# A change to a kernel

A Trainium2 kernel in raw Bass. Each change is traced through the code before it is run; then its result is given, and at the end why.

## The inputs

From the reference program:

~~~python
D_MODEL = 1024
BATCH = 1
SEQ = 256
DEPTH = 2
GRID_W = 64
CTX_LEN = 256
N_MOD = 9
D_FF = 2816
EPS = 1e-6
ROPE_BASE = 10000.0
RET_WIDTH = D_MODEL // 2
RET_HEADS = 4
RET_HEAD_DIM = RET_WIDTH // RET_HEADS
RET_CHUNK = 128
S5_WIDTH = D_MODEL - RET_WIDTH
S5_GROUP = 16
S5_GROUPS = S5_WIDTH // S5_GROUP
S5_STATE = 64
S5_DT_MIN = 0.001
S5_DT_MAX = 0.1
AB_IN_WIDTH = 4 * RET_WIDTH + S5_WIDTH
NA_HEADS = 16
NA_HEAD_DIM = D_MODEL // NA_HEADS
NA_KH_MAX = 8
NA_KW = 16
NA_QBLOCK_W = 16
NA_KSPAN_W = 2 * NA_KW
NEG_INF = -1e30
kernel_name = "hybrid_retention_s5_natten_macaron_dit"
~~~

The reference program's inputs, by name, type and shape:

~~~text
x: float32 [1, 256, 1024]
c: float32 [1, 1024]
ctx: float32 [1, 256, 1024]
c_ctx: float32 [1024]
w_mod: float32 [2, 1024, 9216]
b_mod: float32 [2, 9216]
norm_g: float32 [2, 3, 1024]
ffn_w1: float32 [2, 2, 1024, 5632]
ffn_w2: float32 [2, 2, 2816, 1024]
w_in_ab: float32 [1, 1024, 2560]
w_out_ab: float32 [1, 1024, 1024]
ret_decay_logit: float32 [1, 2, 4]
s5_lam_re: float32 [1, 2, 32, 64]
s5_lam_im: float32 [1, 2, 32, 64]
s5_log_dt: float32 [1, 2, 32]
s5_b_re: float32 [1, 2, 32, 64, 16]
s5_b_im: float32 [1, 2, 32, 64, 16]
s5_c_re: float32 [1, 2, 32, 16, 64]
s5_c_im: float32 [1, 2, 32, 16, 64]
s5_d: float32 [1, 512]
s5_glu_w: float32 [1, 512, 512]
s5_glu_b: float32 [1, 512]
na_w_qkv: float32 [1, 1024, 3072]
na_w_o: float32 [1, 1024, 1024]
na_rpb: float32 [1, 16, 15, 31]
final_g: float32 [1024]
~~~

## The kernel

This version passes the check below. Parts that the changes do not touch are left out, as marked.

~~~python
from contextlib import ExitStack
import numpy as np
import concourse.bass as bass
from concourse import mybir
F32 = mybir.dt.float32
F32R = mybir.dt.float32r
ALU = mybir.AluOpType
ACT = mybir.ActivationFunctionType
AX = mybir.AxisListType
P = 128
D = 1024
KT = D // P
NCTX = 256
NLAT = 256
T = NCTX + NLAT
# ... lines 16 to 35 left out
BASE, SIZE, ORDER = {}, {}, []
_n = 0
for _name, _count in SEGMENTS:
    BASE[_name], SIZE[_name] = _n, _count
    ORDER.append(_name)
    _n += _count
TILES = _n
MOD_BESIDE = {"ffn0.up0": (8, 2, 1, 5), "ffn0.down0": (18, 1, 0, 4), "ffn0.up1": (22, 2, 0, 5),
              "ffn1.up0": (32, 2, 1, 5), "ffn1.down0": (42, 1, 0, 4), "ffn1.up1": (46, 2, 0, 5),
              "ffn2.up0": (56, 2, 1, 5), "ffn2.down0": (66, 1, 0, 4), "ffn2.up1": (70, 2, 0, 1)}
MOD_LOADS = {}
_at = [0, 0]
for _name in ORDER:
    if _name in MOD_BESIDE:
        MOD_LOADS[_name] = tuple(_at)
# ... lines 51 to 56 stand in the diff
MAGIC = 1.5 * 2 ** 23
LN2_HI, LN2_LO = 0.693359375, -2.12194440e-4
TWO_PI = float(np.nextafter(np.float32(2 * np.pi), np.float32(0)))
# ... lines 60 to 91 left out
def weight_tiles(x):
    tiles = np.zeros((TILES, P, 2048), np.float32)
# ... lines 94 to 102 left out
    w_in = column_tiles(x["w_in_ab"][0], 256)
    put("s5_in", w_in[8:])
    put("ret_in", w_in[:8])
    put("glu", column_tiles(x["s5_glu_w"][0], 256))
    put("ab_out", column_tiles(x["w_out_ab"][0], 256))
    qkv = column_tiles(x["na_w_qkv"][0], 256)
    for n, segment in enumerate(("na_q", "na_k", "na_v")):
        put(segment, qkv[4 * n:4 * n + 4])
    put("na_out", column_tiles(x["na_w_o"][0], 256))
    return tiles
def laid_out(x):
    out = {"tiles": weight_tiles(x)}
    out["h"] = np.concatenate([x["ctx"][0], x["x"][0]]).T.reshape(KT, P, T).transpose(1, 0, 2)
    cond = np.stack([x["c_ctx"], x["c"][0]])
    out["cond"] = np.repeat(cond.reshape(1, 2 * D), P, 0)
    out["columns"] = np.concatenate(
# ... lines 119 to 124 stand in the diff
                      .reshape(KT, P, KT, 2 * P))
    def by_state(a):
        return a.reshape(2, 16, 2, 64).transpose(2, 3, 1, 0).reshape(P, 32)
    dt = np.repeat(x["s5_log_dt"][0][:, :, None], 64, 2)
    out["s5_rows"] = np.stack([by_state(a) for a in (x["s5_lam_re"][0], x["s5_lam_im"][0], dt)], 1).reshape(P, 96)
    skip = np.zeros((32, 16, 32), np.float32)
    skip[np.arange(32), :, np.arange(32)] = x["s5_d"][0].reshape(16, 32).T
    out["s5_skip"] = skip.reshape(32, 512)
    b = np.stack([x["s5_b_re"][0], x["s5_b_im"][0]]).reshape(2, 2, 16, 2, 64, 16)
    out["s5_b"] = b.transpose(3, 4, 0, 2, 1, 5).reshape(P, 1024)
    c = np.stack([x["s5_c_re"][0], x["s5_c_im"][0]]).reshape(2, 2, 16, 2, 16, 64)
    out["s5_c"] = c.transpose(3, 5, 0, 2, 1, 4).reshape(P, 1024)
    out["decay"] = np.repeat(x["ret_decay_logit"][0].reshape(1, 8), P, 0)
    p, hd, r, c = np.ogrid[0:P, 0:NH, 0:6, 0:GRID_W]
    at = hd * RELH * RELW + (5 - p // GRID_W + r) * RELW - 48 + p % GRID_W + c
    rpb = x["na_rpb"].reshape(-1)
# ... lines 141 to 146 stand in the diff
        def sbuf(name, shape, dt=F32, scope=ctx):
            return scope.enter_context(nc.sbuf_tensor(name, shape, dt))
        const = sbuf("const", [P, C_END])
# ... lines 150 to 159 left out
        w_raw = sbuf("w_raw", [P, 2, 2048])
        w_hi = sbuf("w_hi", [P, 2, 2048], F32R)
        w_lo = sbuf("w_lo", [P, 2, 2048], F32R)
# ... lines 163 to 171 left out
        sq = sbuf("sq", [P, 2, T])
        sq_acc = sbuf("sq_acc", [P, T])
        stat = sbuf("stat", [P, 2 * 2 * 2 * (P + 1)])
        scaled = sbuf("scaled", [P, 2, T])
        normed = sbuf("normed", [P, 2, T])
# ... lines 177 to 243 left out
        const_in, ident_in, columns_in, cond_in = sem("const_in"), sem("ident_in"), sem("columns_in"), sem("cond_in")
        set_done = sem("set_done")
        cond_ready = sem("cond_ready")
        w_in = [sem("w_in0"), sem("w_in1")]
        hi_ready, lo_ready = sem("hi_ready"), sem("lo_ready")
        pe_done = sem("pe_done")
        ps_free = [sem("ps_free0"), sem("ps_free1")]
        mod_in = [sem("mod_in0"), sem("mod_in1")]
        h_in = [sem(f"h_in{n}") for n in range(KT // 2)]
        start_in = [sem(f"start_in{n}") for n in range(KT)]
        start_even, start_hi, start_lo = sem("start_even"), sem("start_hi"), sem("start_lo")
        start_product, start_copied, start_turned = sem("start_product"), sem("start_copied"), sem("start_turned")
        start_gain = sem("start_gain")
        mod_summed, mod_ready = sem("mod_summed"), sem("mod_ready")
        sil_ready, g_split = sem("sil_ready"), sem("g_split")
        sq_ready, sq_summed = sem("sq_ready"), sem("sq_summed")
        total_ready, std_ready = sem("total_ready"), sem("std_ready")
        rstd_ready, rstd_spread = sem("rstd_ready"), sem("rstd_spread")
        scaled_ready, a_hi_ready = sem("scaled_ready"), sem("a_hi_ready")
        a_ready, gain_ready = sem("a_ready"), sem("gain_ready")
        half_done, h_half, sq_part, half_summed = sem("half_done"), sem("h_half"), sem("sq_part"), sem("half_summed")
        open_hi, open_lo = sem("open_hi"), sem("open_lo")
        g_hi_ready, normed_lat = sem("g_hi_ready"), sem("normed_lat")
        dve_chain = sem("dve_chain")
        final_ready = sem("final_ready")
        s5_sem = {n: sem("s5_" + n) for n in (
# ... lines 270 to 272 left out
        ret_sem = {n: sem("ret_" + n) for n in (
            "loads", "gam_in", "qk", "swapped", "rope", "gam", "exp1", "slope", "least", "cross", "exp2", "mask", "s", "p", "o",
            "osq", "kept", "gated", "sum", "std", "rstd", "spread", "mixed", "cast", "mix", "y_split", "ymix")}
        na_sem = {n: sem("na_" + n) for n in (
# ... lines 277 to 282 stand in the diff
        FFN_AT = [slice(t0, T) for t0 in FFN_T0[:3]] + [LAST_AT]
        NORM_T0 = (0, 0, 0, 0, 0, NCTX, NCTX)
        AFTER_NORM = ("ffn0.up0", "s5_in", "ffn1.up0", "ffn2.up0", "na_k", "ffn3.up0")
        def width(segment):
            if "down" in segment:
                return BLOCKS[int(segment[-1])] * P
            return 4 * 256 if segment == "glu" else 2048
        def g_base(segment):
            return 22 * int(segment[3]) + (BLOCKS[0] if segment.endswith("1") else 0)
        def segment_of(n):
            for s in ORDER:
                if BASE[s] <= n < BASE[s] + SIZE[s]:
# ... lines 295 to 326 left out
        prob = [scaled[:, 0], scaled[:, 1], normed[:, 0], normed[:, 1]]
        decay_of = [sq[:]] + [decay[:, n] for n in range(3)]
        cross_of = [prod[:, 0:512]] + [cross[:, n] for n in range(3)]
        ahead = [scaled[:, 0], scaled[:, 1], normed[:, 0], normed[:, 1]]
        hsq = [sq[:, 0], sq[:, 1], normed[:, 0], normed[:, 1]]
# ... lines 332 to 334 left out
        def early(value, n):
            return isinstance(value, int) and value < n
        def mod_at(segment, it, slot):
            first, per, begin, count = MOD_BESIDE.get(segment, (0, 0, 0, 0))
            if slot >= per or early(it, begin):
                return None
# ... lines 341 to 346 stand in the diff
            return j // 2, j % 2, 2 * (j % 2)
        def q_(name):
# ... lines 349 to 366 left out
        def mixer_loads(sp, segment):
            if segment == "ffn0.down0":
                sp.dma_start(pt[:, 0:3, :].rearrange("p a c -> p (a c)"), i["s5_rows"]).then_inc(s5_sem["rows"], 16)
                sp.dma_start(lgam, i["decay"]).then_inc(ret_sem["gam_in"], 16)
            if segment == "ret_in":
                sp.wait_ge(pe_done, BASE["s5_in"])
                sp.dma_start(lag[:], i["lags"]).then_inc(ret_sem["loads"], 16)
                sp.wait_ge(s5_sem["b"], 2)
                sp.dma_start(skip[:].rearrange("p q c -> p (q c)"), i["s5_skip"]).then_inc(s5_sem["skip"], 16)
            if segment == "ffn1.up0":
                sp.wait_ge(ret_sem["ymix"], 4)
                sp.dma_start(cond[:].rearrange("p v c -> p (v c)"), i["cond"]).then_inc(cond_in, 16)
            if segment in BIAS_BESIDE:
                sp.wait_ge(pe_done, BASE["na_k"])
                n = 8 * BIAS_BESIDE.index(segment)
                sp.dma_start(bias[:, n:n + 8].rearrange("p h r c -> p (h r c)"), i["na_bias"][:, n * 384:(n + 8) * 384]
                             ).then_inc(na_sem["bias"], 16)
        @block.sync
        def _(sp):
            def fetch_mod(segment, it, slot):
                u = mod_at(segment, it, slot)
                if u is None:
                    return
                per, begin = MOD_BESIDE[segment][1:3]
                sp.wait_ge(mod_ready, u if per == 1 or early(it, begin + 1) else u - 1)
                src = i["w_mod"][bass.ds(u, 1)].rearrange("a p c -> (a p) c")
                sp.dma_start(mod_raw[:, slot].rearrange("p a c -> p (a c)"), src).then_inc(mod_in[slot], 16)
            def fetch_weights(n, size, slot):
                if not early(n, 2):
# ... lines 396 to 404 stand in the diff
                        fetch_weights(n + 1, width(segment), 1 - slot)
# ... lines 406 to 411 stand in the diff
            sp.dma_start(columns[:], i["columns"]).then_inc(columns_in, 16)
            for n in range(KT // 2):
                sp.dma_start(h[:, 2 * n:2 * n + 2, :].rearrange("p k t -> p (k t)"),
                             i["h"][:, 2 * n:2 * n + 2, :].rearrange("p k t -> p (k t)")).then_inc(h_in[n], 16)
            sp.dma_start(const[:, C_IDENT:C_IDENT + P], i["const"][:, C_IDENT:C_IDENT + P]).then_inc(ident_in, 16)
# ... lines 417 to 422 left out
                fetch_start(m)
            sp.dma_start(const[:, P:C_END], i["const"][:, P:C_END]).then_inc(const_in, 16)
# ... lines 425 to 430 stand in the diff
                    sp.wait_ge(mod_ready, FIRST_UNITS)
                if segment == "ffn0.down1":
# ... lines 433 to 440 stand in the diff
            for k in range(KT):
                sp.wait_ge(final_ready, k + 1)
                sp.dma_start(out[k], out_t[:, k, :]).then_inc(out_stored, 16)
# ... lines 444 to 454 stand in the diff
                def finish(it, slot):
                    act.wait_ge(pe_done, BASE[segment] + 2 * it + slot + 1)
                    nc.scalar.activation(sil[:, slot, t0:T], ps[slot][:, 0, t0:T], ACT.Silu).then_inc(sil_ready, 1)
                    act.wait_ge(ps_free[slot], BASE[segment] // 2 + it + 1)
                    g = g_hi[:, bass.ds(2 * it + slot, 1), FFN_AT[int(segment[3])]].rearrange("p a t -> p (a t)")
                    nc.scalar.activation(g, gated[:, slot, t0:T], ACT.Copy).then_inc(g_hi_ready, 1)
                def body(it, last):
                    for slot in range(2):
# ... lines 463 to 468 stand in the diff
                    finish(0, 1)
# ... lines 470 to 476 stand in the diff
                t0 = NORM_T0[k_norm]
                per = 1 if "down" in last_h_tile(k_norm) else 2
# ... lines 479 to 484 left out
                nc.scalar.activation(sq[:, slot, t0:T], h[:, bass.ds(k, 1), t0:T].rearrange("p a t -> p (a t)"),
                                     ACT.Square).then_inc(sq_ready, 1)
            def down(segment):
                nxt = segment_of(BASE[segment] + SIZE[segment])
                k_norm = NORM_BESIDE.get(segment)
                tiles = SIZE[segment]
                def step(t, slot, first=False):
                    if segment == "ab_out" and t == 0:
                        pass
                    elif not (isinstance(t, int) and t == tiles - 1):
                        split_hi(BASE[segment] + t + 1, width(segment), 1 - slot)
                    elif nxt:
                        split_hi(BASE[segment] + t + 1, width(nxt), 0)
                    if k_norm and not first:
                        if "down" in segment:
                            square(k_norm, t - 1, 1 - slot)
                        else:
# ... lines 502 to 517 stand in the diff
                        prepare(0)
                else:
                    for t in range(tiles):
                        step(t, t % 2, t == 0)
            def halved_norm(k_norm):
                n = BASE[AFTER_NORM[k_norm]]
                last = range(norm_first(k_norm), KT)
                def square_half(k, half):
# ... lines 526 to 531 left out
                    ins = nc.scalar.activation(sq[:, k % 2, b:e], h[:, k, b:e], ACT.Square)
# ... lines 533 to 542 left out
                nc.scalar.activation(warm[:], eps[:], ACT.Sqrt)
                for k in last:
                    square_half(k, 0)
# ... lines 546 to 552 stand in the diff
                    square_half(k, 1)
                high(3, 0)
                nc.scalar.activation(w_hi[:, 1, 1024:2048], w_raw[:, 1, 1024:2048], ACT.Copy).then_inc(hi_ready, 1)
# ... lines 556 to 577 left out
            def begin():
                def start_rows(m):
# ... lines 580 to 582 left out
                    nc.scalar.activation(start_row[:, m % 2, :], bank[m % 2][:, 0:2 * P], ACT.Copy).then_inc(start_copied, 1)
# ... lines 584 to 588 left out
                for n in range(KT // 2):
# ... lines 590 to 592 left out
                    nc.scalar.activation(scaled[:, n % 2, :], h[:, 2 * n, :], ACT.Square).then_inc(start_even, 1)
# ... lines 594 to 596 left out
                act.wait_ge(w_in[0], 16)
                nc.scalar.activation(w_hi[:, 0, 0:512], w_raw[:, 0, 0:512], ACT.Copy).then_inc(start_hi, 1)
                nc.scalar.activation(w_hi[:, 0, 512:2048], w_raw[:, 0, 512:2048], ACT.Copy).then_inc(hi_ready, 1)
# ... lines 600 to 627 left out
                    nc.scalar.activation(lg[2], lg[1], ACT.Ln, bias=ones[:, 0:1]).then_inc(ret_sem["exp1"], 1)
            def mixer0():
                S, R = s5_sem, ret_sem
# ... lines 631 to 638 stand in the diff
                            ins = nc.scalar.activation(
                                us[32 * s:32 * s + 32, 8 * j + q:8 * j + q + 5:4, :],
                                ps[j][32 * q:32 * q + 32, :, s::4], ACT.Copy)
                    ins.then_inc(S["us_act"], 1)
                def evacuate(j):
                    n = base + j
                    act.wait_ge(pe_done, n + 1)
                    p = ps[j % 2]
                    if j < 4:
                        nc.scalar.activation(qk[:, 2 * j:2 * j + 2, :], p[:, :, :], ACT.Copy).then_inc(R["qk"], 1)
                    elif j < 6:
                        nc.scalar.activation(vtok[:, :, (j - 4) * 256:(j - 3) * 256],
                                             p.rearrange("p a (b c) -> p (a b) c", b=2), ACT.Copy).then_inc(ps_free[j % 2], 1)
# ... lines 652 to 688 left out
                def turned(pair):
                    act.wait_ge(S["turned"], pair + 1)
                    nc.scalar.activation(vt[:, pair % 2].rearrange("p a b -> p (a b)"), bank[1 + pair % 2][:],
                                         ACT.Copy).then_inc(S["vt"], 1)
                def kernel_rows(pair):
# ... lines 694 to 697 left out
                    for s in range(4):
                        at = 224 * ql + 32 * (3 - s)
                        ins = nc.scalar.activation(kt[32 * s:32 * s + 32, b % 2, ql, :], ps_sum[0:32, at:at + P], ACT.Copy)
# ... lines 701 to 706 left out
                                                   bank[0][32 * t:32 * t + 32, q * P:(q + 1) * P], ACT.Gelu_apprx_tanh)
                    ins.then_inc(S["gelu"], 1)
                angles(0)
# ... lines 710 to 716 stand in the diff
                turned(1)
                def slopes(hd):
                    act.wait_ge(R["loads"], 16)
                    act.wait_ge(R["gam"], 2)
                    act.wait_ge(S["v" if hd == 0 else "y"], 16)
                    nc.scalar.activation(decay_of[hd][:, 0, :], lag[:], ACT.Copy, scale=lg[4][:, 4 + hd:5 + hd]).then_inc(R["slope"], 1)
# ... lines 723 to 728 left out
                def keep(hd):
                    act.wait_ge(R["o"], hd + 1)
                    nc.scalar.activation(hsq[hd], ps_sum[:], ACT.Square).then_inc(R["osq"], 1)
                    nc.scalar.activation(heads[:, hd, :], ps_sum[:], ACT.Copy).then_inc(R["kept"], 1)
                def sigmoids(j):
                    act.wait_ge(pe_done, BASE["glu"] + j + 1)
# ... lines 735 to 738 left out
                for b in range(8):
                    if b:
# ... lines 741 to 747 stand in the diff
                        turned(2 * b + 2)
                        turned(2 * b + 3)
# ... lines 750 to 780 left out
                for hd in range(4):
                    act.wait_ge(R["mixed"], hd + 1)
                    nc.scalar.activation(a_hi[:, 4 + hd, :], heads[:, hd, :], ACT.Copy).then_inc(R["cast"], 1)
                down("ab_out")
            def mixer1():
                N = na_sem
                norm(4)
                for segment in ("na_k", "na_q", "na_v"):
                    for j in range(4):
# ... lines 790 to 792 left out
                        act.wait_ge(pe_done, n + 1)
# ... lines 794 to 815 left out
                def copy_turned(j):
# ... lines 817 to 820 left out
                    nc.scalar.activation(prob_t[:, at:at + 2, :], ps[1][:, :, :], ACT.Copy).then_inc(N["copied"], 1)
                def high(tile):
                    act.wait_ge(N["o"], 4 * tile + 4)
                    nc.scalar.activation(
                        a_hi[:, tile, LAST_AT].rearrange("p (r c) -> p r c", c=GRID_W),
                        bank[tile % 2][:, 0:NLAT].rearrange("p (r c) -> p r c", c=GRID_W)[:, :, ::-1],
                        ACT.Copy).then_inc(N["hi"], 1)
# ... lines 828 to 849 left out
        def _(dve):
            chain = [0]
            def link(ins):
# ... lines 853 to 862 stand in the diff
                    c, v = n // 2, n % 2
                    if between and n == 2:
# ... lines 865 to 870 left out
                at = bass.ds(2 * u, 2)
# ... lines 872 to 882 left out
            def up(segment):
                t0 = FFN_T0[int(segment[3])]
                opens = segment in AFTER_NORM
# ... lines 886 to 889 left out
                def low(j, slot):
                    dve.wait_ge(g_hi_ready, g_base(segment) + j + 1)
                    hi, lo = [x[:, bass.ds(j, 1), FFN_AT[int(segment[3])]].rearrange("p a t -> p (a t)") for x in (g_hi, g_lo)]
                    nc.vector.tensor_tensor(lo, gated[:, slot, t0:T], hi.bitcast(F32), ALU.subtract).then_inc(g_split, 1)
                def body(it, last):
                    for slot in range(2):
                        nxt = width(segment) if not (last and slot) else width(segment_of(BASE[segment] + SIZE[segment]))
                        def between():
                            if not early(2 * it + slot, 1):
                                low(2 * it + slot - 1, 1 - slot)
# ... lines 900 to 905 stand in the diff
                    low(0, 0)
                    gating(0, 1)
                else:
# ... lines 909 to 915 stand in the diff
            def residual(n, slot, at, pair, t0, gated_by=gate):
                dve.wait_ge(pe_done, n + 1)
                for m in range(pair):
                    for half, b, e in halves(t0):
                        ins = nc.vector.scalar_tensor_tensor(
                            h[:, bass.ds(at + m, 1), b:e].rearrange("p a t -> p (a t)"),
                            ps[slot][:, m, b:e], gated_by[:, half, bass.ds(at + m, 1)],
                            h[:, bass.ds(at + m, 1), b:e].rearrange("p a t -> p (a t)"), ALU.mult, ALU.add)
                ins.then_inc(ps_free[slot], 1)
            def down(segment):
# ... lines 926 to 932 left out
                nxt = segment_of(BASE[segment] + SIZE[segment])
                def body(it, last):
                    for slot in range(2):
                        n = BASE[segment] + 2 * it + slot
                        def between():
                            if not (last and slot):
                                split_lo(n + 1, width(segment), 1 - slot)
                            elif nxt:
                                split_lo(n + 1, width(nxt), 1 - slot)
                        mod_beside(segment, it, slot, between)
                        if segment == "ffn0.down1" and 2 * it + slot < KT - 1:
                            prepare(2 * it + slot + 1)
                        if segment == "ffn0.down0" and last and slot:
# ... lines 946 to 951 stand in the diff
                else:
                    with dve.Fori(0, SIZE[segment] // 2 - 1) as it:
                        body(it, False)
                body(SIZE[segment] // 2 - 1, True)
            def halved_norm(k_norm):
# ... lines 957 to 965 left out
                def root_mean_half(half):
# ... lines 967 to 970 left out
                    parts = bank[half][:, 0:12].rearrange("p (n t) -> p t n", t=4)
# ... lines 972 to 975 left out
                def scale(k, half):
                    b, e = HALVES[half][1:]
                    if k >= 4:
                        dve.wait_ge(a_ready, made(k_norm, k - 4, half))
                    nc.vector.scalar_tensor_tensor(ahead[k % 4][:, b:e], h[:, k, b:e], gain[:, half, k:k + 1],
                                                   bank[half][:, b:e], ALU.mult, ALU.mult).then_inc(scaled_ready, 1)
                def low(k, half):
                    b, e = HALVES[half][1:]
                    dve.wait_ge(a_hi_ready, made(k_norm, k, half))
                    nc.vector.scalar_tensor_tensor(a_lo[:, k, b:e], ahead[k % 4][:, b:e],
                                                   modv[:, col(k_norm, 0) + k, half:half + 1],
                                                   a_hi[:, k, b:e].bitcast(F32), ALU.add, ALU.subtract).then_inc(a_ready, 1)
# ... lines 988 to 1002 left out
                dve.wait_ge(pe_done, n)
# ... lines 1004 to 1007 left out
                nc.vector.tensor_tensor(w_lo[:, 1, 0:1024], w_raw[:, 1, 0:1024], w_hi[:, 1, 0:1024].bitcast(F32),
                                        ALU.subtract).then_inc(open_lo, 1)
                low(3, 0)
                root_mean_half(1)
                dve.wait_ge(hi_ready, n + 2)
                nc.vector.tensor_tensor(w_lo[:, 1, 1024:2048], w_raw[:, 1, 1024:2048], w_hi[:, 1, 1024:2048].bitcast(F32),
                                        ALU.subtract).then_inc(lo_ready, 1)
# ... lines 1015 to 1021 left out
            def norm(k_norm):
# ... lines 1023 to 1034 left out
                def scale(k):
                    if k >= 4:
                        dve.wait_ge(a_ready, KT * PART_BASE[k_norm] + k - 3)
# ... lines 1038 to 1044 left out
                for k in range(KT):
                    dve.wait_ge(a_hi_ready, KT * PART_BASE[k_norm] + k + 1)
                    nc.vector.scalar_tensor_tensor(a_lo[:, k, LAST_AT], ahead[k % 4][:, NCTX:T],
                                                   modv[:, col(k_norm, 0) + k, 1:2],
                                                   a_hi[:, k, LAST_AT].bitcast(F32), ALU.add, ALU.subtract).then_inc(a_ready, 1)
# ... lines 1050 to 1053 left out
            def begin():
                def scale(k):
                    nc.vector.tensor_tensor(scaled[:, k % 2, :], h[:, k, :], ps_sum[:], ALU.mult).then_inc(scaled_ready, 1)
                for n in range(KT // 2):
# ... lines 1058 to 1062 left out
                    nc.vector.tensor_tensor(sq[:, n % 2, :], scaled[:, n % 2, :], normed[:, n % 2, :], ALU.add).then_inc(sq_ready, 2)
                root_mean(0)
                dve.wait_ge(start_hi, 1)
                nc.vector.tensor_tensor(w_lo[:, 0, 0:512], w_raw[:, 0, 0:512], w_hi[:, 0, 0:512].bitcast(F32),
                                        ALU.subtract).then_inc(start_lo, 1)
# ... lines 1068 to 1071 left out
                for k in range(KT):
# ... lines 1073 to 1084 left out
                    nc.vector.tensor_tensor(a_lo[:, k, :], normed[:, k % 2, :], a_hi[:, k, :].bitcast(F32),
                                            ALU.subtract).then_inc(a_ready, 1)
                    if k < KT - 2:
                        scale(k + 2)
                    if k == 0:
                        dve.wait_ge(hi_ready, 1)
                        nc.vector.tensor_tensor(w_lo[:, 0, 512:2048], w_raw[:, 0, 512:2048], w_hi[:, 0, 512:2048].bitcast(F32),
                                                ALU.subtract).then_inc(lo_ready, 1)
                    if k == 1:
                        split_lo(1, 2048, 1)
            def root_mean(k_norm):
                t0 = NORM_T0[k_norm]
                dve.wait_ge(sq_summed, KT * (k_norm + 1))
                parts = ps_sum[:, 0:4 * (3 if k_norm else KT // 2)].rearrange("p (n t) -> p t n", t=4)
                nc.vector.tensor_reduce(total[:, t0 // P:], parts[:, t0 // P:], AX.X, ALU.add).then_inc(total_ready, 1)
# ... lines 1100 to 1214 left out
            def mixer0():
                S, R = s5_sem, ret_sem
                mul, add, sub = ALU.mult, ALU.add, ALU.subtract
                base = BASE["ret_in"]
                norm(1)
                for j in range(2):
                    dve.wait_ge(pe_done, BASE["s5_in"] + j + 1)
# ... lines 1222 to 1229 stand in the diff
                    ins.then_inc(ps_free[j], 1)
                def build_w(b):
# ... lines 1232 to 1299 left out
                        nc.vector.tensor_tensor(x, x, p, add).then_inc(R["rope"] if m == 0 else ps_free[j % 2], 1)
                dve.wait_ge(S["pads"], 1)
# ... lines 1302 to 1315 stand in the diff
                        fraction(b + 1)
                        build_c(b + 1)
# ... lines 1318 to 1345 left out
                def y_mix(j):
                    dve.wait_ge(ps_free[j], (BASE["glu"] + j) // 2 + 1)
# ... lines 1348 to 1354 left out
                dve.wait_ge(pe_done, BASE["glu"])
# ... lines 1356 to 1378 left out
                dve.wait_ge(pe_done, BASE["glu"] + 2)
# ... lines 1380 to 1404 left out
            def mixer1():
# ... lines 1406 to 1426 left out
                def scale_probs(j):
# ... lines 1428 to 1431 left out
                    for n in range(2):
                        nc.vector.tensor_scalar(prob[at + n], prob[at + n], recip[:, 2 * j + n:2 * j + n + 1], None,
                                                ALU.mult).then_inc(N["scaled"], 1)
                def low(tile):
                    dve.wait_ge(N["hi"], tile + 1)
                    nc.vector.tensor_tensor(
# ... lines 1438 to 1440 left out
                        ALU.subtract).then_inc(N["mix"], 1)
# ... lines 1442 to 1474 left out
        def _(pool):
            def add_squares(k_norm):
                t0 = NORM_T0[k_norm]
                pool.wait_ge(sq_summed, KT * k_norm)
                for k in range(1, KT - 2):
# ... lines 1480 to 1482 left out
                    nc.gpsimd.tensor_tensor(sq_acc[:, t0:T], sq[:, 0, t0:T] if k == 1 else sq_acc[:, t0:T],
                                            sq[:, k % 2, t0:T], ALU.add).then_inc(sq_summed, 2 if k == 1 else 1)
            def mixer0():
# ... lines 1486 to 1490 left out
                pool.wait_ge(pe_done, BASE["s5_in"])
# ... lines 1492 to 1507 left out
        def _(pe):
# ... lines 1509 to 1516 left out
            def up(segment):
                t0 = FFN_T0[int(segment[3])]
                def body(it):
                    for slot in range(2):
                        pe.wait_ge(lo_ready, BASE[segment] + 2 * it + slot + 1)
                        pe.wait_ge(ps_free[slot], BASE[segment] // 2 + it)
                        w = [x[:, slot].rearrange("p (k h f) -> p k h f", k=KT, h=2) for x in (w_hi, w_lo)]
                        for k in range(KT):
                            for m in range(2):
                                mm = three(ps[slot][:, m, t0:T], [x[:, k, m] for x in w],
                                           (a_hi[:, k, FFN_AT[int(segment[3])]], a_lo[:, k, FFN_AT[int(segment[3])]]),
                                           k == 0, k == KT - 1)
                        mm.then_inc(pe_done, 1)
                opens = segment in AFTER_NORM
# ... lines 1531 to 1536 left out
            def down(segment):
# ... lines 1538 to 1540 left out
                def tile(it, slot):
                    pe.wait_ge(lo_ready, BASE[segment] + 2 * it + slot + 1)
# ... lines 1543 to 1550 left out
                    mm.then_inc(pe_done, 1)
                its = SIZE[segment] // 2
# ... lines 1553 to 1560 left out
            def close(k_norm, K, pair, weights, rows):
# ... lines 1562 to 1569 left out
                pe.wait_ge(lo_ready, n + 1)
# ... lines 1571 to 1586 left out
                if first == KT - 1:
                    half_sums(sq[:, 0], 1, 1).then_inc(sq_summed, 1)
                part(range(5, 6), 1)
                spread_half(k_norm, 0)
                part(range(6, K), 1).then_inc(pe_done, 1)
# ... lines 1592 to 1602 left out
            def halved_opening(k_norm):
                n = BASE[AFTER_NORM[k_norm]]
                def unit(slot, k, b, e, half):
# ... lines 1606 to 1608 left out
                    for m in range(2):
                        lo = (lambda: pe.wait_ge(a_ready, made(k_norm, k, half))) if slot == 0 and m == 0 else None
                        mm = three(ps[slot][:, m, b:e], [x[:, k, m] for x in w], (a_hi[:, k, b:e], a_lo[:, k, b:e]),
                                   k == 0 and half == 0, k == KT - 1, lo)
                    if k == KT - 1:
                        mm.then_inc(pe_done, 1)
                pe.wait_ge(lo_ready, n + 1)
# ... lines 1616 to 1619 left out
                for k in range(norm_first(k_norm), KT):
                    half_sums(sq[:, k % 2], k - KT + 3, 1).then_inc(sq_summed, 1)
# ... lines 1622 to 1631 left out
                for slot, k in ((0, 4), (0, 5), (0, 6), (0, 7), (1, 4), (1, 5), (1, 6), (1, 7)):
                    if (slot, k) == (1, 4):
                        pe.wait_ge(lo_ready, n + 2)
                    unit(slot, k, 0, T, 1)
            def norm(k_norm):
# ... lines 1637 to 1639 left out
                for k in (KT - 2, KT - 1):
                    pe.wait_ge(sq_ready, KT * k_norm + k + 1)
                    sums(sq[:, k % 2], k - KT + 3, t0).then_inc(sq_summed, 1)
# ... lines 1643 to 1647 left out
            def begin():
# ... lines 1649 to 1664 left out
                def first_products(slot, k):
                    if slot == 0:
                        if k == 0:
                            pe.wait_ge(start_lo, 1)
                        if k == 2:
                            pe.wait_ge(lo_ready, 1)
                        pe.wait_ge(a_hi_ready, k + 1)
                    elif k == 0:
                        pe.wait_ge(lo_ready, 2)
# ... lines 1674 to 1677 left out
                    if slot == 0:
                        pe.wait_ge(a_ready, k + 1)
                    for m in range(2):
                        mm = pe.matmul(ps[slot][:, m, :], w[0][:, k, m], a_lo[:, k, :], start=False, stop=(k == KT - 1))
                    if k == KT - 1:
                        mm.then_inc(pe_done, 1)
                pe.wait_ge(set_done, 6)
                pe.wait_ge(cond_ready, 1)
                for n in range(KT // 2):
                    pe.wait_ge(sq_ready, 2 * n + 2)
                    sums(sq[:, n % 2], n, 0).then_inc(sq_summed, 2)
# ... lines 1689 to 1710 left out
            def opening(k_norm):
# ... lines 1712 to 1715 left out
                for slot, k in order:
                    if k == 0:
                        pe.wait_ge(lo_ready, n + slot + 1)
# ... lines 1719 to 1722 left out
                    w = [x[:, slot].rearrange("p (k h f) -> p k h f", k=KT, h=2) for x in (w_hi, w_lo)]
                    for m in range(2):
                        lo = (lambda: pe.wait_ge(a_ready, KT * PART_BASE[k_norm] + k + 1)) if slot == 0 and m == 0 else None
                        mm = three(ps[slot][:, m, t0:T], [x[:, k, m] for x in w],
                                   (a_hi[:, k, LAST_AT], a_lo[:, k, LAST_AT]), k == 0, k == KT - 1, lo)
                    if k == KT - 1:
                        mm.then_inc(pe_done, 1)
            def mixer0():
# ... lines 1731 to 1733 left out
                    return x.rearrange("p n c -> p (n c)")
                def in_scan_order(x, d):
                    return x.rearrange("p (b j) -> p b j", b=2)[:, :, ::-1] if d else x
# ... lines 1737 to 1743 stand in the diff
                        for t in ((0, 1, 2), (3,))[part]:
                            o = ps[slot][:, t // 2, (t % 2) * 256:(t % 2) * 256 + 256]
# ... lines 1746 to 1748 left out
                    else:
                        w = [x[:, slot].rearrange("p (k m f) -> p k m f", k=KT, m=2) for x in (w_hi, w_lo)]
# ... lines 1751 to 1754 left out
                    if part == 1:
                        mm.then_inc(pe_done, 1)
# ... lines 1757 to 1851 left out
                def glu_tile(j):
                    n = BASE["glu"] + j
                    pe.wait_ge(lo_ready, n + 1)
# ... lines 1855 to 1859 left out
                    mm.then_inc(pe_done, 1)
                def out_tile(j, ks):
                    n = BASE["ab_out"] + j
                    pe.wait_ge(lo_ready, n + 1)
# ... lines 1864 to 1873 left out
                    if k == 3:
                        mm.then_inc(pe_done, 1)
                for b in range(8):
# ... lines 1877 to 1887 left out
                    else:
                        for n in (6, 7):
                            pe.wait_ge(ps_free[n % 2], (BASE["ret_in"] + n) // 2 + 1)
# ... lines 1891 to 1913 left out
                pe.wait_ge(ps_free[1], (BASE["glu"] + 1) // 2 + 1)
# ... lines 1915 to 1927 left out
            def pair_tile_from(segment, j):
                n, slot = BASE[segment] + j, j % 2
                pe.wait_ge(lo_ready, n + 1)
# ... lines 1931 to 1936 left out
                mm.then_inc(pe_done, 1)
            def pair_tile(segment, j, K, at, before=None, t0=0, rows=None):
                n, slot = BASE[segment] + j, j % 2
                pe.wait_ge(lo_ready, n + 1)
# ... lines 1941 to 1949 left out
                mm.then_inc(pe_done, 1)
            def value_tile(segment, j):
                n, slot = BASE[segment] + j, j % 2
                pe.wait_ge(lo_ready, n + 1)
# ... lines 1954 to 1960 left out
                mm.then_inc(pe_done, 1)
            def mixer1():
# ... lines 1963 to 1980 left out
                def turn_probs(j):
# ... lines 1982 to 1984 left out
                    for n in range(2):
                        pe.wait_ge(N["scaled"], 2 * j + n + 1)
# ... lines 1987 to 2042 left out
~~~

## The check

Each version is built for the chip and then run in the instruction-level simulator with its race detector on. The run must end, and the outputs must be finite and agree with the reference within bounds. A version can fail by a data race, a semaphore race, a deadlock, NaN or inf, wrong values, a read of memory that it has not written, or a refusal by the build. The simulator fills memory that was never written with NaN and refuses most reads of bytes that still belong to an earlier tile. The race detector takes semaphore waits and drains, with what follows from them, as order. Queue order serves between TensorE's matmuls and transposes, except in the row-tile case below; on another engine it does not order a compute instruction's write after an earlier compute instruction's read, whatever the distance. It also counts as data races, when nothing orders them, two engines on one PSUM bank and 32-partition quadrant, reads included; two matmuls from different row tiles of one tiling mode into one bank and quadrant; and two Pool instructions in which different Q7 cores both read or both write the same 16 partitions, the cores being counted from each operand's start partition. A wait on an engine's compute instruction covers its earlier compute instructions. Most reads of SBUF or PSUM bytes last written under another tensor's name are refused, padding included.

## Change 1, to the kernel above

~~~diff
--- before.py
+++ after.py
@@ -51,6 +51,7 @@
         for _slot in range(MOD_BESIDE[_name][1]):
             _at[_slot] += MOD_BESIDE[_name][3]
 BIAS_BESIDE = ("na_q", "na_v")
+PIECES = 16
 C_BIAS, C_GAIN, C_GLU, C_COND = 0, 2 * CHUNKS, 2 * CHUNKS + 56, 2 * CHUNKS + 60
 C_PICK = C_COND + 2 * KT
 COLUMNS = C_PICK + 2
@@ -119,6 +120,8 @@
         [by_partition(x["b_mod"]), by_partition(x["norm_g"]), by_partition(x["final_g"]), by_partition(x["s5_glu_b"]),
          cond.reshape(2, KT, P).transpose(2, 1, 0).reshape(P, 2 * KT),
          (np.arange(P)[:, None] % 32 == np.arange(2)).astype(np.float32)], 1)
+    out["split"] = (out["tiles"][BASE["ret_in"]:BASE["ret_in"] + 8].reshape(8, P, 2, 1024).transpose(0, 2, 1, 3)
+                    .reshape(PIECES, P, 1024))
     out["w_mod"] = (x["w_mod"].transpose(0, 2, 1).reshape(UNITS_MOD, 2, P, D).transpose(0, 2, 1, 3)
                     .reshape(UNITS_MOD, P, 2 * D))
     out["w_start"] = (x["w_mod"][0][:, 0:2 * D].reshape(KT, P, 2, KT, P).transpose(3, 1, 0, 2, 4)
@@ -141,6 +144,7 @@
     out["na_bias"] = rpb[np.clip(at, 0, rpb.size - 1)].reshape(P, NH * 6 * GRID_W)
     return {n: np.ascontiguousarray(a) for n, a in out.items()}
 def program(nc, i, out):
+    parts = nc.dram_tensor("parts", (PIECES, 2, P, 1024), F32, kind="Internal").ap()
     with ExitStack() as ctx:
         def sem(name):
             return ctx.enter_context(nc.semaphore(name))
@@ -277,6 +281,8 @@
             "bias", "masked", "s", "added", "max", "exp", "recip", "scaled", "turned", "copied", "o",
             "hi", "mix")}
         out_stored = sem("out_stored")
+        piece_in, piece_hi, piece_lo, piece_stored = sem("piece_in"), sem("piece_hi"), sem("piece_lo"), sem("piece_stored")
+        parts_in = [sem("parts_in0"), sem("parts_in1")]
         NORM_OF = (0, 2, 3, 5)
         FFN_T0 = (0, 0, 0, NCTX)
         LAST_AT = slice(112, 112 + NLAT)
@@ -341,6 +347,15 @@
             if begin + count < SIZE[segment] // 2 and not early(it, begin + count):
                 return None
             return first + per * (it - begin) + slot if begin else first + per * it + slot
+        def piece_at(segment, it, slot):
+            if segment == "ffn0.up0" and not early(it, 1):
+                return 2 * it + slot - 2
+            if segment == "ffn0.down0" and not (isinstance(it, int) and it == 3):
+                return 2 * it + slot + 10
+            return None
+        piece_raw = scaled[:].rearrange("p s t -> p (s t)")
+        piece_high = normed[:].rearrange("p s t -> p (s t)").bitcast(F32R)
+        piece_low = sq[:].rearrange("p s t -> p (s t)").bitcast(F32R)
         score_bank = [ps_all[:, 0:2, :], banks[:, 2:4, :]]
         PAIRS = UNITS // 2
         def pair_of(j):
@@ -396,9 +411,38 @@
                     sp.wait_ge(lo_ready, n - 1)
                 src = i["tiles"][bass.ds(n, 1), :, 0:size].rearrange("a p c -> (a p) c")
                 sp.dma_start(w_raw[:, slot, 0:size], src).then_inc(w_in[slot], 16)
+            def store_piece(p):
+                sp.wait_ge(piece_hi, p + 1)
+                sp.dma_start(parts[bass.ds(p, 1), 0].rearrange("a p c -> (a p) c"), piece_high.bitcast(F32)).then_inc(piece_stored, 16)
+                sp.wait_ge(piece_lo, p + 1)
+                sp.dma_start(parts[bass.ds(p, 1), 1].rearrange("a p c -> (a p) c"), piece_low.bitcast(F32)).then_inc(piece_stored, 16)
+            def load_piece(p):
+                if early(p, 1):
+                    sp.wait_ge(a_ready, KT)
+                src = i["split"][bass.ds(p, 1)].rearrange("a p c -> (a p) c")
+                sp.dma_start(piece_raw, src).then_inc(piece_in, 16)
+            def fetch_parts(j):
+                sp.wait_ge(pe_done, BASE["ret_in"] + j - 1)
+                sp.dma_start(w_hi[:, j % 2].bitcast(F32).rearrange("p (a c) -> p a c", a=2),
+                             parts[2 * j:2 * j + 2, 0].rearrange("a p c -> p a c")).then_inc(parts_in[j % 2], 16)
+                sp.dma_start(w_lo[:, j % 2].bitcast(F32).rearrange("p (a c) -> p a c", a=2),
+                             parts[2 * j:2 * j + 2, 1].rearrange("a p c -> p a c")).then_inc(parts_in[j % 2], 16)
+            def retention_input():
+                for j in range(1, 8):
+                    fetch_parts(j)
+                    if j <= 2:
+                        sp.wait_ge(lo_ready, BASE["ret_in"])
+                        sp.dma_start(w_raw[:, j - 1, 0:width("glu")], i["tiles"][BASE["glu"] + j - 1, :, 0:width("glu")]
+                                     ).then_inc(w_in[j - 1], 16)
             def body(segment, it, last):
                 for slot in range(2):
                     n = BASE[segment] + 2 * it + slot
+                    if segment == "s5_in" and slot == 1:
+                        sp.wait_ge(piece_stored, 32 * PIECES)
+                        fetch_parts(0)
+                        continue
+                    if segment == "glu" and slot == 0:
+                        continue
                     if early(n, 1):
                         pass
                     elif not (last and slot):
@@ -406,6 +450,13 @@
                     elif segment_of(BASE[segment] + SIZE[segment]):
                         fetch_weights(n + 1, width(segment_of(BASE[segment] + SIZE[segment])), 0)
                     fetch_mod(segment, it, slot)
+                    p = piece_at(segment, it, slot)
+                    if p is not None:
+                        if not early(p, 1):
+                            store_piece(p - 1)
+                        load_piece(p)
+                    elif segment == "ffn0.down0" and slot == 0:
+                        store_piece(PIECES - 1)
             def fetch_start(m):
                 sp.dma_start(start_w[:, m].rearrange("p k c -> p (k c)"), i["w_start"][m].rearrange("p k c -> p (k c)")
                              ).then_inc(start_in[m], 16)
@@ -425,6 +476,9 @@
             sp.dma_start(cond[:].rearrange("p v c -> p (v c)"), i["cond"]).then_inc(cond_in, 16)
             for segment in ORDER:
                 mixer_loads(sp, segment)
+                if segment == "ret_in":
+                    retention_input()
+                    continue
                 its = SIZE[segment] // 2
                 body(segment, 0, its == 1)
                 if segment == "ffn0.up0":
@@ -433,8 +487,10 @@
                     sp.wait_ge(mod_ready, 32)
                     sp.dma_start(b_raw[:].rearrange("p n c k -> p (n c k)"), i["s5_b"]).then_inc(s5_sem["loads"], 16)
                     sp.dma_start(c_in[:].rearrange("p n c k -> p (n c k)"), i["s5_c"]).then_inc(s5_sem["loads"], 16)
+                if segment == "ffn0.up0":
+                    body(segment, 1, False)
                 if its > 2:
-                    with sp.Fori(1, its - 1) as it:
+                    with sp.Fori(2 if segment == "ffn0.up0" else 1, its - 1) as it:
                         body(segment, it, False)
                 if its > 1:
                     body(segment, its - 1, True)
@@ -444,11 +500,20 @@
             sp.wait_ge(out_stored, 16 * KT)
         @block.scalar
         def _(act):
-            def split_hi(n, size, slot):
-                act.wait_ge(w_in[slot], 8 * (n + 2 - slot))
+            passed = [0]
+            def split_hi(n, size, slot, count=1):
+                act.wait_ge(w_in[slot], 8 * (n + 2 - slot) - passed[0])
                 if not early(n, 2):
                     act.wait_ge(pe_done, n - 1)
-                nc.scalar.activation(w_hi[:, slot, 0:size], w_raw[:, slot, 0:size], ACT.Copy).then_inc(hi_ready, 1)
+                nc.scalar.activation(w_hi[:, slot, 0:size], w_raw[:, slot, 0:size], ACT.Copy).then_inc(hi_ready, count)
+            def piece_to_high(p):
+                if p is not None:
+                    act.wait_ge(piece_in, 16 * (p + 1))
+                    if early(p, 1):
+                        act.wait_ge(a_ready, KT)
+                    else:
+                        act.wait_ge(piece_stored, 32 * p)
+                    nc.scalar.activation(piece_high, piece_raw, ACT.Copy).then_inc(piece_hi, 1)
             def up(segment):
                 t0 = FFN_T0[int(segment[3])]
                 opens = segment in AFTER_NORM
@@ -463,6 +528,7 @@
                         nxt = width(segment) if not (last and slot) else width(segment_of(BASE[segment] + SIZE[segment]))
                         split_hi(BASE[segment] + 2 * it + slot + 1, nxt, 1 - slot)
                         finish(it, slot)
+                        piece_to_high(piece_at(segment, it, slot))
                 if opens:
                     split_hi(BASE[segment] + 2, width(segment), 0)
                     finish(0, 0)
@@ -470,7 +536,9 @@
                     if segment in ("ffn0.up0", "ffn1.up0"):
                         act.wait_ge(cond_in, 16 if segment == "ffn0.up0" else 32)
                         nc.scalar.activation(cond[:], cond[:], ACT.Silu).then_inc(cond_ready, 1)
-                with act.Fori(1 if opens else 0, SIZE[segment] // 2 - 1) as it:
+                if segment == "ffn0.up0":
+                    body(1, False)
+                with act.Fori(2 if segment == "ffn0.up0" else 1 if opens else 0, SIZE[segment] // 2 - 1) as it:
                     body(it, False)
                 body(SIZE[segment] // 2 - 1, True)
             def square(k_norm, k, slot):
@@ -502,16 +570,19 @@
                             for m in range(2):
                                 square(k_norm, 2 * t - 2 + m, m)
                 if segment == "ffn0.down1":
+                    act.wait_ge(piece_stored, 32 * PIECES)
                     for t in range(tiles):
                         step(t, t % 2, t == 0)
                         if t < tiles - 1:
                             prepare(t + 1)
                 elif "down" in segment:
-                    step(0, 0, True)
-                    step(1, 1)
+                    for slot in range(2):
+                        step(slot, slot, slot == 0)
+                        piece_to_high(piece_at(segment, 0, slot))
                     with act.Fori(1, tiles // 2 - 1) as it:
                         for slot in range(2):
                             step(2 * it + slot, slot)
+                            piece_to_high(piece_at(segment, it, slot))
                     step(tiles - 2, 0)
                     step(tiles - 1, 1)
                     if segment == "ffn0.down0":
@@ -546,7 +617,7 @@
                 root(0)
                 for k in range(3):
                     high(k, 0)
-                act.wait_ge(w_in[1], 8 * (n + 2))
+                act.wait_ge(w_in[1], 8 * (n + 2) - passed[0])
                 act.wait_ge(pe_done, n)
                 nc.scalar.activation(w_hi[:, 1, 0:1024], w_raw[:, 1, 0:1024], ACT.Copy).then_inc(open_hi, 1)
                 for k in last:
@@ -631,8 +702,6 @@
                 base = BASE["ret_in"]
                 norm(1)
                 for j in range(2):
-                    if j == 0:
-                        split_hi(BASE["ret_in"], 2048, 0)
                     act.wait_ge(pe_done, BASE["s5_in"] + j + 1)
                     for q in range(0, 2):
                         for s in range(4):
@@ -710,7 +779,6 @@
                 present_outputs(0)
                 scan_rates(0)
                 scan_rates(1)
-                split_hi(base + 1, 2048, 1)
                 sines(0)
                 evacuate(0)
                 turned(0)
@@ -741,7 +809,9 @@
                         gelu(2 * b - 1)
                     kernel_rows(2 * b)
                     kernel_rows(2 * b + 1)
-                    split_hi(base + b + 2, 2048 if b < 6 else width("glu"), b % 2)
+                    if b >= 6:
+                        passed[0] = 64
+                        split_hi(base + b + 2, width("glu"), b % 2, 9 if b == 6 else 1)
                     if b < 7:
                         angles(b + 1)
                         present_outputs(b + 1)
@@ -853,10 +923,16 @@
                 chain[0] += 1
                 ins.then_inc(dve_chain, 1)
                 dve.wait_ge(dve_chain, chain[0])
-            def split_lo(n, size, slot):
+            def split_lo(n, size, slot, count=1):
                 dve.wait_ge(hi_ready, n + 1)
                 nc.vector.tensor_tensor(w_lo[:, slot, 0:size], w_raw[:, slot, 0:size],
-                                        w_hi[:, slot, 0:size].bitcast(F32), ALU.subtract).then_inc(lo_ready, 1)
+                                        w_hi[:, slot, 0:size].bitcast(F32), ALU.subtract).then_inc(lo_ready, count)
+            def piece_to_low(p):
+                if p is not None:
+                    dve.wait_ge(piece_hi, p + 1)
+                    if not early(p, 1):
+                        dve.wait_ge(piece_stored, 32 * p)
+                    nc.vector.tensor_tensor(piece_low, piece_raw, piece_high.bitcast(F32), ALU.subtract).then_inc(piece_lo, 1)
             def mod_unit(u, raw, junk, acc, between=None):
                 done = 4 * (u - FIRST_UNITS)
                 for n in range(4):
@@ -900,6 +976,7 @@
                             split_lo(BASE[segment] + 2 * it + slot + 1, nxt, 1 - slot)
                         mod_beside(segment, it, slot, between)
                         gating(it, slot)
+                        piece_to_low(piece_at(segment, it, slot))
                 if opens:
                     split_lo(BASE[segment] + 2, width(segment), 0)
                     gating(0, 0)
@@ -909,7 +986,9 @@
                     body(0, False)
                 if segment in ("ffn0.up0", "ffn1.up0"):
                     dve.wait_ge(cond_ready, 2 if segment == "ffn0.up0" else 3)
-                with dve.Fori(1, SIZE[segment] // 2 - 1) as it:
+                if segment == "ffn0.up0":
+                    body(1, False)
+                with dve.Fori(2 if segment == "ffn0.up0" else 1, SIZE[segment] // 2 - 1) as it:
                     body(it, False)
                 body(SIZE[segment] // 2 - 1, True)
                 low(SIZE[segment] - 1, 1)
@@ -946,6 +1025,7 @@
                             prepare(0)
                         if not (last and slot and closing(segment)):
                             residual(n, slot, 2 * it + slot, 1, FFN_T0[f])
+                        piece_to_low(piece_at(segment, it, slot))
                 if segment == "ffn0.down1":
                     for it in range(SIZE[segment] // 2 - 1):
                         body(it, False)
@@ -1222,8 +1302,6 @@
                     for q in range(2, 4):
                         for s in range(4):
                             if q == 3 and s == 3:
-                                if j == 0:
-                                    split_lo(BASE["ret_in"], 2048, 0)
                                 dve.wait_ge(S["us_act"], j + 1)
                             ins = nc.vector.tensor_copy(us[32 * s:32 * s + 32, 8 * j + q:8 * j + q + 5:4, :],
                                                         ps[j][32 * q:32 * q + 32, :, s::4])
@@ -1302,14 +1380,13 @@
                 build_w(0)
                 fraction(0)
                 build_c(0)
-                split_lo(base + 1, 2048, 1)
                 for b in range(8):
                     rotate(2 * b)
                     turn_back(2 * b)
                     if b < 7:
                         build_w(b + 1)
-                    if b < 7:
-                        split_lo(base + b + 2, 2048 if b < 6 else width("glu"), b % 2)
+                    if b == 6:
+                        split_lo(base + 8, width("glu"), 0, 9)
                     rotate(2 * b + 1)
                     turn_back(2 * b + 1)
                     if b < 7:
@@ -1737,7 +1814,7 @@
                 def input_tile(j, part):
                     n, slot = BASE["ret_in"] + j, j % 2
                     if part == 0:
-                        pe.wait_ge(lo_ready, n + 1)
+                        pe.wait_ge(parts_in[slot], 32 * (j // 2 + 1))
                         pe.wait_ge(ps_free[slot], n // 2)
                     if j in (4, 5):
                         w = [x[:, slot].rearrange("p (k f) -> p k f", k=KT) for x in (w_hi, w_lo)]
~~~

### Trace

1. The diff in order:
- `PIECES = 16`.
- Host array `split`: the eight ret_in tiles cut into 16 pieces of [128, 1024].
- DRAM tensor `parts` (16, 2, P, 1024).
- Semaphores `piece_in/hi/lo/stored` and `parts_in[2]`.
- `piece_at`, with three views: `piece_raw` on `scaled`, `piece_high` on `normed`, `piece_low` on `sq`.
- SP: `store_piece`, `load_piece`, `fetch_parts`, `retention_input`. `body` skips s5_in slot 1 and glu slot 0. up0 iteration 1 is peeled.
- ACT: `passed`, a `count` argument, `piece_to_high`, peeled loops, a `piece_stored` wait in down1, and ret_in splits removed.
- DVE: the mirror of that.
- PE: `input_tile` waits on `parts_in` instead of `lo_ready`.

2. Sizes. `MOD_BESIDE` together with `begin + count` fits up0 = 12 tiles, down0 = 8, up1 = 10 and down1 = 8. That gives BASE s5_in = 38, ret_in = 40, glu = 48, ab_out = 50.

3. Do all engines name the same pieces?
- In up0, SP runs body(0) with p None, body(1) with p = 0, 1, Fori(2,5) with p = 2..7, and body(5) with p = 8, 9.
- ACT and DVE open with iteration 0, which handles no piece, then run 1, 2..4 and 5.
- In down0, SP and ACT peel iteration 0 (p = 10, 11), loop over 1 and 2 (p = 12..15), and iteration 3 gives None.
- DVE runs Fori(0,3) with a register, so `isinstance` is false and p = 10..15. Its body(3, True) gives None.
- At iteration 3, slot 0, SP's `elif` stores piece 15. The total is 16 on every engine.

4. Reuse of the three buffers.
- Load p follows `store_piece(p - 1)`, which waits for `piece_hi` p and `piece_lo` p. Both readers of `scaled` are then finished.
- ACT overwrites `normed` after `piece_stored` 32p. For p = 5 that is 160 = 5 pieces × 2 stores × 16.
- DVE overwrites `sq` after the same value. It also waits `piece_hi` p+1, so it reads the new high part.
- Can store p's own increments meet the 32p wait? That store needs `piece_hi` p+1, and ACT passed 32p before producing it. The count is unambiguous.

5. First use, p = 0. SP and ACT wait `a_ready` 8. The eighth a_lo subtract reads `normed` after `normed_lat` 8, so scaling, ACT's read and DVE's read are past. For `sq`, DVE's `root_mean(0)` waited `sq_summed` 8, so the PE reads are done. The first reuse is ordered.

6. Does SP block in a cycle? At tile n it issues weights n+1 and the mod fetch, then waits for ACT and DVE to finish piece p-1. Those engines do that in their body for tile n-1. They need weights n, issued one body earlier, plus `piece_in` and the stores below p-1, also already issued. PE tile n-1 needs weights already split. No cycle forms.

7. The peel makes `it` a Python 1, so `early(it, begin + 1)` is now true in `fetch_mod`. At (1,0) u = 8 waits `mod_ready` 8, and at (1,1) u = 9 waits 9. Unit 8 is done by DVE at (1,0) in `mod_beside`, ahead of its `piece_to_low(0)`, with its data already requested. This is stricter but still satisfiable.

8. Leaving the piece phase. ACT waits `piece_stored` 512 before down1, where `square` begins writing `sq`. SP stored piece 15 during down0. Later DVE writes to `scaled` and `normed` follow ACT's squares through `sq_summed`. Whether `prepare(0)` at the end of down0, or the scratch of `mod_beside`, touches `sq`, `scaled` or `normed` lies in omitted lines, so no fault can be read from that.

9. DRAM round trip. SP waits 512 = 32·16 before `fetch_parts(0)`, so every byte of `parts` has landed. The Trainium skill's DMA page requires the full completion count before a dependent DMA, and the wait supplies it. `reshape(8,P,2,1024).transpose(0,2,1,3)` puts piece 2j+a at tile j, columns 1024a onward. The destination `(a c)` view restores exactly that. The bitcasts keep both sides of each DMA F32, so no cast occurs; the bytes were rounded when ACT and DVE wrote them as F32R.

10. Writes into w_hi and w_lo.
- j = 0 waits `pe_done` 39: tile 38 (slot 0) is consumed.
- j = 1 waits 40: tile 39 (slot 1) is consumed.
- j = 7 waits 46: tile 45 is consumed.
- PE waits `parts_in[slot]` 32·(j//2+1): 32 for j = 0 and 1, 128 for j = 7. The next pair into a slot is issued only after the previous tile there finished, so increments do not mix.

11. Weight counts around glu. ret_in no longer loads `w_raw`, so each slot lacks 4·16 = 64.
- For n = 48, ACT waits 8·50 − 64 = 336. Even tiles 0..38 give 20 loads, 320, and glu 0 makes 336.
- For n = 49 it is 8·50 − 64 = 336, again 20 + 1 loads.
- `halved_norm` also subtracts `passed[0]`.
- `hi_ready` stands at 40 and +9 makes 49, which `split_lo(48)` waits for. `lo_ready` goes 40 → 49, which PE's glu tile 0 waits for. Then glu 1 makes 50.

12. glu loads. `retention_input` waits `lo_ready` 40, so tiles 38 and 39 are split and both `w_raw` slots are free. SP's glu body skips slot 0. Slot 1 fetches tile 50 after `lo_ready` 49. No tile is fetched twice or lost.

13. Split 48 overwrites `w_hi[:, 0]` after `pe_done` 47, so tile 46 has been read. Split 49 waits 48. Both directions are ordered.

14. Waits lost with the removed blocks.
- ACT lost `pe_done` 39 and 40, but its s5_in evacuation waits the same values.
- `us` keeps its `us_act` wait, and `ps_free` still orders PE's ret_in output after both evacuations.
- For b = 0..5, ACT lost `pe_done` base+b+1 and DVE lost `hi_ready`, which had also ordered DVE behind ACT's `kernel_rows(2b + 1)`. `evacuate` and `turned` carry their own waits. The waits of `build_w`, `fraction`, `build_c` and `kernel_rows` are largely omitted, so a hidden reliance cannot be shown.

15. Legality. Copies and subtracts of 1024 SBUF columns match the shapes, and the three buffers hold exactly 2·512 values. No new SBUF is taken. The riskiest new access is the DMA into `w_hi[:, j % 2]`, closed by `sp.wait_ge(pe_done, BASE["ret_in"] + j - 1)` and PE's `parts_in` wait. The remaining risk is a race on order formerly supplied by the removed splits, or a hidden scratch use of the piece buffers. The forecast is a pass.

Verdict before the run: it passes the check (chance of passing: 73 in 100).

### Result

The version passed the check. It also gave the right result on a Trainium2 chip.

## Why change 1 passed

A near version failed with a semaphore race:

~~~text
SemaphoreRace: PE (I-7664) waits for semaphore $106 w_in0 >= 336, which can be met by SP (I-392) (incremented it to 336) and also by SP (I-398) (incremented it to 352): on hardware the wait may pass after either.
~~~

From that version to this one:

~~~diff
--- before.py
+++ after.py
@@ -427,11 +427,12 @@
                              parts[2 * j:2 * j + 2, 0].rearrange("a p c -> p a c")).then_inc(parts_in[j % 2], 16)
                 sp.dma_start(w_lo[:, j % 2].bitcast(F32).rearrange("p (a c) -> p a c", a=2),
-                             parts[2 * j:2 * j + 2, 1].rearrange("a p c -> p a c")).then_inc(w_in[j % 2], 16)
+                             parts[2 * j:2 * j + 2, 1].rearrange("a p c -> p a c")).then_inc(parts_in[j % 2], 16)
             def retention_input():
-                for j in range(2):
-                    sp.wait_ge(lo_ready, BASE["ret_in"] - 1 + j)
-                    sp.dma_start(w_raw[:, j, 0:width("glu")], i["tiles"][BASE["glu"] + j, :, 0:width("glu")]).then_inc(w_in[j], 16)
                 for j in range(1, 8):
                     fetch_parts(j)
+                    if j <= 2:
+                        sp.wait_ge(lo_ready, BASE["ret_in"])
+                        sp.dma_start(w_raw[:, j - 1, 0:width("glu")], i["tiles"][BASE["glu"] + j - 1, :, 0:width("glu")]
+                                     ).then_inc(w_in[j - 1], 16)
             def body(segment, it, last):
                 for slot in range(2):
@@ -500,6 +501,7 @@
         @block.scalar
         def _(act):
+            passed = [0]
             def split_hi(n, size, slot, count=1):
-                act.wait_ge(w_in[slot], 8 * (n + 2 - slot))
+                act.wait_ge(w_in[slot], 8 * (n + 2 - slot) - passed[0])
                 if not early(n, 2):
                     act.wait_ge(pe_done, n - 1)
@@ -616,5 +618,5 @@
                 for k in range(3):
                     high(k, 0)
-                act.wait_ge(w_in[1], 8 * (n + 2))
+                act.wait_ge(w_in[1], 8 * (n + 2) - passed[0])
                 act.wait_ge(pe_done, n)
                 nc.scalar.activation(w_hi[:, 1, 0:1024], w_raw[:, 1, 0:1024], ACT.Copy).then_inc(open_hi, 1)
@@ -809,4 +811,5 @@
                     kernel_rows(2 * b + 1)
                     if b >= 6:
+                        passed[0] = 64
                         split_hi(base + b + 2, width("glu"), b % 2, 9 if b == 6 else 1)
                     if b < 7:
@@ -1812,6 +1815,5 @@
                     n, slot = BASE["ret_in"] + j, j % 2
                     if part == 0:
-                        pe.wait_ge(parts_in[slot], 16 * (j // 2 + 1))
-                        pe.wait_ge(w_in[slot], 8 * (n + 2 - slot))
+                        pe.wait_ge(parts_in[slot], 32 * (j // 2 + 1))
                         pe.wait_ge(ps_free[slot], n // 2)
                     if j in (4, 5):
~~~

The easiest place to break is the moment when the ret_in parts and the glu weights are both in flight. SP issues both streams, and PE and ACT must tell them apart.

The near version let the `w_lo` part DMA add to `w_in[j % 2]`. PE's tile 40 waited `w_in[slot]` at 8·(40+2) = 336. Twenty even tiles, 0 to 38, had brought it to 320. The low part of piece pair 0 (likely I-392) made 336. The glu load into `w_raw` slot 0 (likely I-398) made 352 and was ordered neither behind PE's wait nor behind the increment to 336 that the wait counts, so either could meet it. The message states that either could meet it. The Trainium skill's DMA page also warns that two DMAs in flight on one semaphore can fill each other's count.

Here both part DMAs add to `parts_in`, and PE waits `32 * (j // 2 + 1)`, which needs both. The next pair for that slot waits `sp.wait_ge(pe_done, BASE["ret_in"] + j - 1)`, so PE's wait has already passed.

`w_in[0]` now gets only the glu load, 320 to 336. ACT waits 8·50 − 64 = 336. The following load, tile 50, waits `lo_ready` 49, which comes after that split.

The trace in hindsight. The forecast was right. Step 10 decided it for `parts_in`: 32 for j = 0 and 1, 128 for j = 7, with `pe_done` 39, 40 and 46 before the fetches. Steps 11 and 12 closed `w_in`: 20 loads, 336, and tile 50 behind `lo_ready` 49. Step 2 inferred segment sizes from omitted tables; the near message's 336 fits BASE ret_in = 40. Step 8 (scratch use, and the order given to `sq_summed`) and step 14 (waits lost with the splits) rested on left-out lines. The simulator pass settles both for its race detector. The chip's right result is one observation and does not prove order there.

To carry over. When a second DMA stream is added beside a weight prefetch, list every increment of each semaphore, and check that the next increment is ordered after the wait for the present count, or after the increments that this wait counts.
